# A change to a kernel

A Trainium2 kernel in raw Bass for eight cores. Each change is traced through the code before it is run; then its result is given, and at the end why.

## The inputs

From the reference program:

~~~python
D_MODEL = 1024
BATCH = 32
SEQ = 2048
DEPTH = 2
DEC_BATCH = 16
DEC_SEQ = 32
D_MIX = D_MODEL
W_A = D_MIX // 2
W_B = D_MIX - W_A
H_A = 8
DH_A = W_A // H_A
A_CHUNK = 128
CONV_K = 31
CONV_STATE = CONV_K - 1
D_IN = 3 * W_A + 3 * W_B
ALPHA = (2 * DEPTH) ** 0.25
BETA = (8 * DEPTH) ** -0.25
LN_EPS = 1e-5
def setup_inputs(seed: int = 0) -> dict:
    key = jax.random.key(seed)
    ks = jax.random.split(key, 16)
    f32 = jnp.float32
    nrm = lambda k, s: jax.random.normal(k, s, dtype=f32)
    return {
        "x_prompt": nrm(ks[0], (BATCH, SEQ, D_MODEL)),
        "x_sample": nrm(ks[1], (DEC_BATCH, DEC_SEQ, D_MODEL)),
        "cache_conv": 0.5 * nrm(ks[2], (DEPTH, DEC_BATCH, CONV_STATE, W_B)),
        "w_in": nrm(ks[3], (DEPTH, D_MODEL, D_IN)) * D_MODEL ** -0.5,
        "a_ln_g": 1.0 + 0.02 * nrm(ks[4], (DEPTH, W_A)),
        "a_ln_b": 0.02 * nrm(ks[5], (DEPTH, W_A)),
        "a_ws": nrm(ks[6], (DEPTH, H_A, A_CHUNK, A_CHUNK)) * (0.5 * A_CHUNK ** -0.5),
        "a_bias": 1.0 + 0.02 * nrm(ks[7], (DEPTH, H_A, A_CHUNK)),
        "b_conv_w": nrm(ks[8], (DEPTH, CONV_K, W_B)) * CONV_K ** -0.5,
        "b_conv_b": 0.02 * nrm(ks[9], (DEPTH, W_B)),
        "b_ln_g": 1.0 + 0.02 * nrm(ks[10], (DEPTH, W_B)),
        "b_ln_b": 0.02 * nrm(ks[11], (DEPTH, W_B)),
        "w_out": nrm(ks[12], (DEPTH, D_MIX, D_MODEL)) * (D_MIX ** -0.5 * BETA),
        "post_ln_g": 1.0 + 0.02 * nrm(ks[13], (DEPTH, D_MODEL)),
        "post_ln_b": 0.02 * nrm(ks[14], (DEPTH, D_MODEL)),
    }
~~~

## The kernel

This version passes the check below. Parts that the changes do not touch are left out, as marked.

~~~python
import contextlib
import numpy as np
import concourse.bass as bass
import concourse.mybir as mybir
from concourse.bass_utils import run_bass_kernel_spmd
F32 = mybir.dt.float32
BF16 = mybir.dt.bfloat16
I32 = mybir.dt.int32
AF = mybir.ActivationFunctionType
ALU = mybir.AluOpType
NCORES = 8
D = 1024
DEPTH = 2
SEQ = 2048
DEC_SEQ = 32
WA = 512
CONV_K = 31
HIST = 30
ALPHA = float((2 * DEPTH) ** 0.25)
LN_EPS = 1e-5
TT = 512
NBANK = 8
WBLOCKS = {"bg": 2048, "bv": 1536, "gb": 2560, "v": 512, "u": 0, "ga": 1024, "o0": 0, "o1": 512}
WNAMES = list(WBLOCKS)
class Unit:
    def __init__(self, n, layer, tile, first, last, sample, nj, pt, row0, segs, seqs):
        self.n, self.layer, self.tile = n, layer, tile
        self.first, self.last, self.sample = first, last, sample
        self.nj, self.pt, self.row0, self.segs, self.seqs = nj, pt, row0, segs, seqs
        self.T = sum(k for _, k in segs)
class Ring:
    def __init__(self, size):
        self.size, self.uses, self.at, self.emptied = size, [], {}, {"A": 0, "D": 0}
    def add(self, key, eng):
        self.emptied[eng] += 1
        self.at[key] = len(self.uses)
        self.uses.append((eng, self.emptied[eng]))
    def buf(self, key):
        return self.at[key] % self.size
    def full(self, key):
        return self.at[key] + 1
    def empty(self, key):
        return self.uses[self.at[key]][1]
    def before(self, key):
        i = self.at[key] - self.size
        return self.uses[i] if i >= 0 else None
def build_nc(n_seq=4, seq_len=SEQ, n_samp=2):
    assert seq_len % TT == 0
    nc = bass.Bass("TRN2", target_bir_lowering=False)
    dr = lambda name, shape, dt=F32, kind="ExternalInput": nc.dram_tensor(name, shape, dt, kind=kind).ap()
    tiles_per_seq = seq_len // TT
    n_tiles = n_seq * tiles_per_seq
    NS = n_samp * DEC_SEQ
    NTOK = n_tiles * TT + NS
# ... lines 55 to 77 left out
    units = []
    for l in range(DEPTH):
        for t in range(n_tiles + 1):
# ... lines 81 to 83 left out
            if t < n_tiles:
                units.append(Unit(len(units), l, t, t % tiles_per_seq == 0, t % tiles_per_seq == tiles_per_seq - 1,
                                  False, 4, 128, t * TT, [(0, TT)], [t // tiles_per_seq]))
    NU = len(units)
    LU = NU // DEPTH
    of_tile = {un.tile: un for un in units[:LU]}
    J, SB, CV = [0], [0], [0]
    CH = [[0] for _ in range(4)]
    for un in units:
        J.append(J[-1] + un.nj)
        SB.append(SB[-1] + 16 * 16)
        CV.append(CV[-1] + (len(un.segs) if un.last else 0))
        for j in range(4):
            CH[j].append(CH[j][-1] + (1 if j < un.nj else 0))
    LASTS = [0]
    TL = [0]
    for un in units:
        TL.append(TL[-1] + int(not un.sample))
        LASTS.append(LASTS[-1] + int(un.last))
    pb = Ring(NBANK)
    def ring_out(p):
        for i in range(2 * p.nj):
            pb.add((p.n, "out", i), "D")
    def ring_sample(un):
        n = un.n
        for kind, cnt in [("bg", 4), ("bv", 4), ("gb", 4), ("v", un.nj), ("u", 4), ("ga", 4)]:
            for m in range(cnt):
                pb.add((n, kind, m), "D" if kind == "bv" else "A")
        ring_out(units[n - 1])
        for kind, cnt in [("conv", 4), ("sgu", 4)]:
            for m in range(cnt):
                pb.add((n, kind, m), "D" if kind == "sgu" else "A")
        pb.add((n, "mean", 0), "A")
        pb.add((n, "sq", 0), "D")
    for un in units:
# ... lines 119 to 162 left out
    with es:
        sb = lambda name, shape, dt=F32: es.enter_context(nc.sbuf_tensor(name, shape, dt))
        sem = lambda name: es.enter_context(nc.semaphore("s_" + name))
        s_grp = sem("grp")
        s_ev = {"A": sem("ev_act"), "D": sem("ev_dve")}
# ... lines 168 to 173 left out
        s_pg = sem("pg")
# ... lines 175 to 182 left out
        s_w = {b: sem("w_" + b) for b in WNAMES}
# ... lines 184 to 187 left out
        s_xload = [sem(f"xload{i}") for i in range(4)]
# ... lines 189 to 192 left out
        s_sb = sem("sb")
# ... lines 194 to 206 left out
        s_rn = sem("rn")
# ... lines 208 to 218 left out
        W = {b: sb("w_" + b, [128, 8, 512], BF16) for b in WNAMES}
        xT = [sb(f"xT{i}", [128, 8, TT], BF16) for i in range(2)]
        yT = sb("yT", [128, 8, TT], BF16)
        xres = [sb(f"xres{i}", [128, D]) for i in range(4)]
# ... lines 223 to 229 left out
        csq = sb("csq", [128, 4, TT])
# ... lines 231 to 237 left out
        pst = sb("pst", [128, 4, 2, 2])
# ... lines 239 to 265 left out
        def b_tanh(un, m):
            return rstd_b[:, 64 * m:64 * m + un.T] if un.sample else tmpa[m][:, 0:un.T]
        def b_gb(un, m):
            return rstd_b[:, 256 + 64 * m:256 + 64 * m + un.T] if un.sample else sgb[:, m, 0:un.T]
        def b_v(un, j):
            return mean_sb[:un.pt, :] if un.sample else tmpa[j][:un.pt, :]
        def b_u(un, m):
            return vnx[:, 64 * m:64 * m + un.T] if un.sample else tTt[:, m, 0:un.T]
        def b_ga(un, m):
            return vnx[:, 256 + 64 * m:256 + 64 * m + un.T] if un.sample else tmpa[m][:, 0:un.T]
        def b_sgu(un, m):
            return tmpd[m][:, 64:64 + un.T] if un.sample else tmpd[m][:, 0:un.T]
        banks = [es.enter_context(nc.psum_tensor(f"pb{i}", [128, 512], F32)) for i in range(NBANK)]
        bank = lambda key: banks[pb.buf(key)]
        def views(un):
            if un.sample:
                return a2T[:, :, 0:128].rearrange("p m (s c) -> p m s c", c=64), Sb
            return a2T[:, :, :].unsqueeze(2), Sb
        def xT_ready(n):
            if n < LU:
                return s_xT[n % 2], 16 * (n // 2 + 1)
            return s_xTt[n % 2], 16 * len([i for i in range(LU, n + 1) if i % 2 == n % 2])
        def pe_free(e, key):
            if pb.before(key):
                eng, c = pb.before(key)
                e.wait_ge(s_ev[eng], c)
        def pe_in_block(e, un, kind):
            x = xT[un.n % 2]
            if un.n == LU:
                e.wait_ge(s_w[kind], 16 if kind == "bg" else 32)
            elif un.n == 0 and kind != "bg":
                e.wait_ge(s_w[kind], 16)
            for m in range(4):
                if un.n == 0 and kind == "bg" and m % 2 == 0:
# ... lines 300 to 302 left out
                for k in range(8):
                    ins = e.matmul(bank(key)[:, 0:un.T], lhsT=W[kind][:, k, 128 * m:128 * m + 128], rhs=x[:, k, 0:un.T],
                                   start=(k == 0), stop=(k == 7))
                ins.then_inc(s_grp, 1)
        def pe_v(e, un):
            x = xT[un.n % 2]
            if un.n % LU == 0:
                e.wait_ge(s_w["v"], 16 * (un.layer + 1))
            for j in range(un.nj):
                key = (un.n, "v", j)
                pe_free(e, key)
                for k in range(8):
                    ins = e.matmul(bank(key)[:un.pt, :], lhsT=x[:, k, 128 * j:128 * j + un.pt], rhs=W["v"][:, k, :],
                                   start=(k == 0), stop=(k == 7))
                ins.then_inc(s_grp, 1)
        def pe_conv(e, un):
            a2v, Sv = views(un)
            if un.n % LU == 0:
                e.wait_ge(s_wst, un.layer + 1)
            e.wait_ge(s_sb, SB[un.n + 1])
            for m in range(4):
                key = (un.n, "conv", m)
                pe_free(e, key)
                for mm in range(8):
                    for g in range(4):
# ... lines 328 to 334 left out
                        ins = e.matmul(out, lhsT=Wst[:, 4 * m + g, mm, :], rhs=rhs, start=(mm == 0), stop=(mm == 7),
                                       tile_position=(0, 32 * g))
                ins.then_inc(s_grp, 1)
        def pe_stats(e, un):
            for b, kind in enumerate(["mean", "sq"]):
                key = (un.n, kind, 0)
                pe_free(e, key)
                e.wait_ge(s_cadd, 6 * un.n + 5 + b)
                e.matmul(bank(key)[:, 0:un.T], lhsT=onesb[:], rhs=csum[:, b, 0:un.T], start=True, stop=True).then_inc(s_grp, 1)
        def pe_bias(e):
            for l in range(DEPTH):
                key = ("bt", l)
                pe_free(e, key)
                e.wait_ge(s_wmk, l + 1)
                e.wait_ge(s_vbb, l + 1)
                for m in range(4):
                    for hh in range(2):
                        h = 2 * m + hh
                        ins = e.matmul(bank(key)[64 * hh:64 * hh + 64, 128 * m:128 * m + 128], lhsT=vbb[l][:, 64 * h:64 * h + 64],
                                       rhs=WmT[l][:, h, :], start=True, stop=True, tile_position=(0, 64 * hh))
                ins.then_inc(s_grp, 1)
        def pe_sgu(e, un):
            l = un.layer
# ... lines 358 to 360 left out
            for m in range(4):
# ... lines 362 to 369 left out
                else:
                    for j in range(un.nj):
                        for hh in range(2):
                            h = 2 * m + hh
                            ins = e.matmul(bank(key)[64 * hh:64 * hh + 64, 128 * j:128 * j + 128],
                                           lhsT=vn[:, j, 64 * h:64 * h + 64], rhs=WmT[l][:, h, :], start=True, stop=True,
                                           tile_position=(0, 64 * hh))
                ins.then_inc(s_grp, 1)
        def pe_out(e, un):
            if un.n % LU == 0:
                e.wait_ge(s_w["o0"], 16 * (un.layer + 1))
                e.wait_ge(s_w["o1"], 16 * (un.layer + 1))
            e.wait_ge(s_ya, 4 * un.n + 4)
            e.wait_ge(s_yb, 4 * un.n + 4)
            for j in range(un.nj):
                for n2 in range(2):
                    key = (un.n, "out", 2 * j + n2)
                    pe_free(e, key)
                    for k in range(8):
                        ins = e.matmul(bank(key)[:un.pt, :], lhsT=yT[:, k, 128 * j:128 * j + un.pt],
                                       rhs=W["o0" if n2 == 0 else "o1"][:, k, :], start=(k == 0), stop=(k == 7))
                    ins.then_inc(s_grp, 1)
        def pe_program(e):
            e.wait_ge(s_set, 4)
# ... lines 394 to 432 left out
        def act_cs(e, un):
            n, l, T = un.n, un.layer, un.T
            for m in range(4):
                e.wait_ge(s_cn, 8 * n + 2 * m + 2)
                e.activation(out=cT[:, m, 0:T], in_=cT[:, m, 0:T], func=AF.Silu, scale=bgc(l, m),
                             bias=bbc(l, m)).then_inc(s_cs, 1)
        def act_out(e, un):
            n, PT = un.n, un.pt
            for j in range(un.nj):
                for n2 in range(2):
                    key = (n, "out", 2 * j + n2)
                    e.wait_ge(s_ev["D"], pb.empty(key))
                    if J[n] + j:
                        e.wait_ge(s_sq, 2 * (J[n] + j) + n2 - 1)
                    e.activation(out=junk[:PT, n2, :], in_=xres[j][:PT, 512 * n2:512 * n2 + 512], func=AF.Square,
                                 accum_out=pst[:PT, j, 1, n2:n2 + 1]).then_inc(s_sq, 1)
        def act_bg(e, un):
            n, T = un.n, un.T
            for m in range(4):
                key = (n, "bg", m)
                e.wait_ge(s_grp, pb.full(key))
                if un.sample:
                    e.wait_ge(s_cn, 8 * n)
                elif n:
                    e.wait_ge(s_um, 4 * (n - 1) + m + 1)
                e.activation(out=b_tanh(un, m), in_=bank(key)[:, 0:T], func=AF.Tanh, scale=0.5).then_inc(s_ev["A"], 1)
        def act_gb(e, un):
            n, T = un.n, un.T
            if n and not un.sample:
                e.wait_ge(s_yb, 4 * n)
            for m in range(4):
                key = (n, "gb", m)
                e.wait_ge(s_grp, pb.full(key))
                e.activation(out=b_gb(un, m), in_=bank(key)[:, 0:T], func=AF.Silu).then_inc(s_ev["A"], 1)
        def act_conv(e, un):
            n, l, T = un.n, un.layer, un.T
            if n:
                e.wait_ge(s_ya, 4 * n)
                e.wait_ge(s_yb, 4 * n)
            else:
                e.wait_ge(s_vec, 16)
            for m in range(4):
                key = (n, "conv", m)
                e.wait_ge(s_grp, pb.full(key))
                e.activation(out=cT[:, m, 0:T], in_=bank(key)[:, 0:T], func=AF.Identity, bias=cbc(l, m), scale=1.0)
                e.activation(out=csq[:, m, 0:T], in_=bank(key)[:, 0:T], func=AF.Square, bias=cbc(l, m),
                             scale=1.0).then_inc(s_ev["A"], 1)
        def act_mean(e, un):
            n, T = un.n, un.T
            key = (n, "mean", 0)
            e.wait_ge(s_grp, pb.full(key))
            if n:
                e.wait_ge(s_sq, 2 * J[n])
            e.copy(out=mean_sb[:, 0:T], in_=bank(key)[:, 0:T])
            e.activation(out=nt_a[:, 0:T], in_=bank(key)[:, 0:T], func=AF.Square).then_inc(s_ev["A"], 1)
        def act_std(e, un):
            n, T = un.n, un.T
            e.wait_ge(s_ev["D"], pb.empty((n, "sq", 0)))
            e.activation(out=rstd_b[:, 0:T], in_=nt_a[:, 0:T], func=AF.Sqrt).then_inc(s_std, 1)
        def act_v(e, un):
            n, PT = un.n, un.pt
            e.wait_ge(s_ev["D"], pb.empty((n, "bv", 3)))
            for j in range(un.nj):
                key = (n, "v", j)
                e.wait_ge(s_grp, pb.full(key))
                e.activation(out=b_v(un, j), in_=bank(key)[:PT, :], func=AF.Gelu).then_inc(s_ev["A"], 1)
        def act_u(e, un):
            n, T = un.n, un.T
            if n and units[n - 1].sample:
                e.wait_ge(s_ovs, 16 * (un.layer + 1))
            for m in range(4):
                key = (n, "u", m)
                e.wait_ge(s_grp, pb.full(key))
                e.activation(out=b_u(un, m), in_=bank(key)[:, 0:T], func=AF.Gelu).then_inc(s_ev["A"], 1)
        def act_vn(e, un):
            n, l, PT = un.n, un.layer, un.pt
            e.wait_ge(s_vsh, n + 1)
            for j in range(un.nj):
                e.activation(out=vn[:PT, j, :], in_=b_v(un, j), func=AF.Identity, scale=sm1[:PT, j:j + 1],
                             bias=sm4[:PT, j:j + 1]).then_inc(s_vn, 1)
        def act_nav(e, un):
            PT = un.pt
            e.wait_ge(s_ya, 4 * un.n)
            e.activation(out=ostage, in_=b_v(un, 0), func=AF.Identity, scale=sm1[:PT, 0:1],
                         bias=sm4[:PT, 0:1]).then_inc(s_vf, 1)
            e.wait_ge(s_vf, un.layer + 1)
        def act_ga(e, un):
            n, T = un.n, un.T
            e.wait_ge(s_vn, J[n + 1])
            for m in range(4):
                key = (n, "ga", m)
                e.wait_ge(s_grp, pb.full(key))
                e.activation(out=b_ga(un, m), in_=bank(key)[:, 0:T], func=AF.Silu).then_inc(s_ev["A"], 1)
        def act_unit(e, un):
            n = un.n
            act_bg(e, un)
            act_gb(e, un)
            if un.sample:
# ... lines 531 to 535 left out
                act_out(e, units[n - 1])
                act_conv(e, un)
                act_nav(e, un)
                act_mean(e, un)
                act_cs(e, un)
                return
            if n:
                act_out(e, units[n - 1])
                if units[n - 1].sample:
                    act_v(e, un)
                    act_conv(e, un)
                    act_u(e, un)
                    act_vn(e, un)
                    act_mean(e, un)
                    act_std(e, un)
                else:
                    act_conv(e, un)
                    act_v(e, un)
                    act_mean(e, un)
                    act_std(e, un)
                    act_u(e, un)
                    act_vn(e, un)
                act_ga(e, un)
            else:
                act_v(e, un)
                act_u(e, un)
                act_vn(e, un)
# ... lines 563 to 568 left out
        def act_program(e):
            for un in units:
                act_unit(e, un)
            act_out(e, units[-1])
        def dve_wst(e, l):
            e.scalar_tensor_tensor(
                out=Wst[:].rearrange("p g m c -> p (g m) c"),
                in0=wTt[:, l].rearrange("p g m -> p (g m)").unsqueeze(2).broadcast_to([128, 128, 32]), scalar=0.5,
                in1=i32m[:].unsqueeze(1).broadcast_to([128, 128, 32]), op0=ALU.mult, op1=ALU.mult).then_inc(s_wst, 1)
        def dve_prologue(e):
            e.memset(onesb[:], 1.0 / 512.0).then_inc(s_set, 1)
            e.memset(a2T[:], 0.0).then_inc(s_set, 1)
            e.memset(WmTs[0][:], 0.0).then_inc(s_set, 1)
            e.memset(WmTs[1][:], 0.0).then_inc(s_set, 1)
            e.wait_ge(s_cw, 16 * 2)
            dve_wst(e, 0)
            e.wait_ge(s_tril, 16)
            e.tensor_copy(out=trilb[:], in_=tril_f).then_inc(s_trb, 1)
        def dve_bias_operands(e):
            e.wait_ge(s_trb, 1)
            e.wait_ge(s_avb, 16 * DEPTH)
            for l in range(DEPTH):
                e.tensor_copy(out=vbb[l], in_=avb_f[l]).then_inc(s_vbb, 1)
            e.wait_ge(s_wm, 16 * DEPTH)
            for l in range(DEPTH):
                e.tensor_tensor(out=WmT[l][:], in0=WmT[l][:], in1=trilb[:].unsqueeze(1).broadcast_to([128, 8, 128]),
                                op=ALU.mult).then_inc(s_wmk, 1)
        def dve_bias(e):
            for l in range(DEPTH):
                key = ("bt", l)
                e.wait_ge(s_bt0, 16 * 2 * DEPTH)
                e.wait_ge(s_grp, pb.full(key))
                e.tensor_tensor(out=Bt[l][:], in0=bank(key)[:, :].rearrange("p (m q) -> p m q", q=128), in1=Bt[l][:],
                                op=ALU.add).then_inc(s_ev["D"], 1)
            e.wait_ge(s_ev["D"], pb.empty(("bt", DEPTH - 1)))
        def dve_yb(e, un):
            n, T = un.n, un.T
            for m in range(4):
                e.wait_ge(s_cs, 4 * n + m + 1)
                e.tensor_tensor(out=yT[:, 4 + m, 0:T], in0=cT[:, m, 0:T], in1=b_gb(un, m), op=ALU.mult).then_inc(s_yb, 1)
        def dve_norm(e, un, j):
            n, PT = un.n, un.pt
            xr = xres[j]
            e.wait_ge(s_ps, J[n] + j + 1)
            e.scalar_tensor_tensor(out=xr[:PT, :], in0=xr[:PT, :], scalar=psc[:PT, j, 0:1], in1=pg[:PT, :],
                                   op0=ALU.subtract, op1=ALU.mult).then_inc(s_wb, 1)
            e.wait_ge(s_wb, J[n] + j + 1)
            e.scalar_tensor_tensor(out=xr[:PT, :], in0=xr[:PT, :], scalar=prs[:PT, j:j + 1], in1=pbb[:PT, :],
                                   op0=ALU.mult, op1=ALU.add).then_inc(s_xo, 1)
        def dve_out(e, un, nxt=None):
            n, PT = un.n, un.pt
            for j in range(un.nj):
                for n2 in range(2):
                    key = (n, "out", 2 * j + n2)
                    e.wait_ge(s_grp, pb.full(key))
                    if n2 == 0:
                        e.wait_ge(s_xload[j], 16 * CH[j][n + 1])
                    e.scalar_tensor_tensor(out=xres[j][:PT, 512 * n2:512 * n2 + 512], in0=xres[j][:PT, 512 * n2:512 * n2 + 512],
                                           scalar=ALPHA, in1=bank(key)[:PT, :], op0=ALU.mult, op1=ALU.add,
                                           accum_out=pst[:PT, j, 0, n2:n2 + 1]).then_inc(s_ev["D"], 1)
                if j == 0 and n % LU == 0:
                    e.wait_ge(s_pg, 16 * 2 * (un.layer + 1))
                if j:
                    dve_norm(e, un, j - 1)
            if nxt is not None:
                dve_csum(e, nxt)
            dve_norm(e, un, un.nj - 1)
        def dve_nav(e, un):
            l = un.layer
            e.wait_ge(s_avl, 16 * 2 * (l + 1))
            e.wait_ge(s_vf, l + 1)
            e.tensor_tensor(out=ostage, in0=ostage, in1=avg_s, op=ALU.mult).then_inc(s_vfd, 1)
            e.wait_ge(s_vfd, 2 * l + 1)
            e.tensor_tensor(out=ostage, in0=ostage, in1=avb_s, op=ALU.add).then_inc(s_vfd, 1)
        def dve_bv(e, un):
            n, segs = un.n, un.segs
            a2v, Sv = views(un)
            e.wait_ge(s_hist, n + 1)
            if un.last and CV[n]:
                e.wait_ge(s_ocs, 16 * CV[n])
            for m in range(4):
                key = (n, "bv", m)
                e.wait_ge(s_ev["A"], pb.empty((n, "bg", m)))
                e.wait_ge(s_grp, pb.full(key))
                for s, (c0, w) in enumerate(segs):
                    ins = e.scalar_tensor_tensor(out=a2v[:, m, s, HIST:HIST + w], in0=b_tanh(un, m)[:, c0:c0 + w], scalar=1.0,
                                                 in1=bank(key)[:, c0:c0 + w], op0=ALU.add, op1=ALU.mult)
                if un.last:
                    for s, (c0, w) in enumerate(segs):
                        ins = e.scalar_tensor_tensor(out=alast[:, m, s, :], in0=b_tanh(un, m)[:, c0 + w - 32:c0 + w], scalar=1.0,
                                                     in1=bank(key)[:, c0 + w - 32:c0 + w], op0=ALU.add, op1=ALU.mult)
                ins.then_inc(s_ev["D"], 1)
        def dve_csum(e, un):
            n, T = un.n, un.T
            c = lambda m: cT[:, m, 0:T]
            q = lambda m: csq[:, m, 0:T]
            acc = rstd_b[:, 0:T]
            a0 = 6 * n
            e.wait_ge(s_ev["A"], pb.empty((n, "conv", 1)))
            e.tensor_tensor(out=acc, in0=c(0), in1=c(1), op=ALU.add).then_inc(s_cadd, 1)
            e.tensor_tensor(out=q(0), in0=q(0), in1=q(1), op=ALU.add).then_inc(s_cadd, 1)
            e.wait_ge(s_ev["A"], pb.empty((n, "conv", 2)))
            e.wait_ge(s_cadd, a0 + 2)
            e.tensor_tensor(out=acc, in0=acc, in1=c(2), op=ALU.add).then_inc(s_cadd, 1)
            e.tensor_tensor(out=q(0), in0=q(0), in1=q(2), op=ALU.add).then_inc(s_cadd, 1)
            e.wait_ge(s_ev["A"], pb.empty((n, "conv", 3)))
            e.wait_ge(s_cadd, a0 + 4)
            e.tensor_tensor(out=csum[:, 0, 0:T], in0=acc, in1=c(3), op=ALU.add).then_inc(s_cadd, 1)
            e.tensor_tensor(out=csum[:, 1, 0:T], in0=q(0), in1=q(3), op=ALU.add).then_inc(s_cadd, 1)
        def dve_var(e, un):
            n, T = un.n, un.T
            key = (n, "sq", 0)
            e.wait_ge(s_ev["A"], pb.empty((n, "mean", 0)))
            e.wait_ge(s_grp, pb.full(key))
            e.scalar_tensor_tensor(out=nt_a[:, 0:T], in0=bank(key)[:, 0:T], scalar=LN_EPS, in1=nt_a[:, 0:T],
                                   op0=ALU.add, op1=ALU.subtract).then_inc(s_ev["D"], 1)
        def dve_recip(e, un):
            e.wait_ge(s_std, TL[un.n + 1])
            e.reciprocal(out=rstd_b[:, 0:un.T], in_=rstd_b[:, 0:un.T]).then_inc(s_rs, 1)
        def dve_newton(e, un):
            n, T = un.n, un.T
            key = (n, "sq", 0)
            x, y = nt_a[:, 0:T], rstd_b[:, 0:T]
            ta, xh = tmpd[0][:, 0:T], tmpd[2][:, 0:T]
            r0 = 9 * un.layer
            e.wait_ge(s_ev["D"], pb.empty(key))
            e.tensor_scalar(out=y.bitcast(I32), in0=x.bitcast(I32), scalar1=1, scalar2=None,
                            op0=ALU.arith_shift_right).then_inc(s_rn, 1)
            e.wait_ge(s_rn, r0 + 1)
            e.tensor_scalar(out=y.bitcast(I32), in0=y.bitcast(I32), scalar1=-1, scalar2=0x5f3759df, op0=ALU.mult,
                            op1=ALU.add).then_inc(s_rn, 1)
            e.tensor_scalar(out=xh, in0=x, scalar1=-0.5, scalar2=None, op0=ALU.mult).then_inc(s_rn, 1)
            for it in range(2):
                e.wait_ge(s_rn, r0 + 3 * it + 3)
                e.tensor_tensor(out=ta, in0=y, in1=y, op=ALU.mult).then_inc(s_rn, 1)
                e.wait_ge(s_rn, r0 + 3 * it + 4)
                e.tensor_tensor(out=ta, in0=ta, in1=xh, op=ALU.mult).then_inc(s_rn, 1)
                e.wait_ge(s_rn, r0 + 3 * it + 5)
                e.scalar_tensor_tensor(out=y, in0=ta, scalar=1.5, in1=y, op0=ALU.add, op1=ALU.mult).then_inc(s_rn, 1)
        def dve_vbn(e, un):
            n, nj, PT = un.n, un.nj, un.pt
            for j in range(nj):
                e.wait_ge(s_ev["A"], pb.empty((n, "v", j)))
                e.bn_stats(out=st6v[:PT, j, :], in_=b_v(un, j)).then_inc(s_bn, 1)
                e.wait_ge(s_bn, J[n] + j + 1)
                e.bn_aggr(out=mv[:PT, j, :], in_=st6v[:PT, j, :]).then_inc(s_mv, 1)
        def dve_vshift(e, un):
            n, nj, PT = un.n, un.nj, un.pt
            e.wait_ge(s_vrs, n + 1)
            e.wait_ge(s_mv, J[n + 1])
            e.scalar_tensor_tensor(out=sm4[:PT, 0:nj], in0=mv[:PT, 0:nj, 0], scalar=-1.0, in1=sm1[:PT, 0:nj],
                                   op0=ALU.mult, op1=ALU.mult).then_inc(s_vsh, 1)
        def dve_cnorm(e, un):
            n, T = un.n, un.T
            if un.sample:
                e.wait_ge(s_rn, 9 * un.layer + 9)
            else:
                e.wait_ge(s_rs, TL[n + 1])
            for m in range(4):
                e.tensor_tensor(out=cT[:, m, 0:T], in0=cT[:, m, 0:T], in1=mean_sb[:, 0:T], op=ALU.subtract).then_inc(s_cn, 1)
                e.wait_ge(s_cn, 8 * n + 2 * m + 1)
                e.tensor_tensor(out=cT[:, m, 0:T], in0=cT[:, m, 0:T], in1=rstd_b[:, 0:T], op=ALU.mult).then_inc(s_cn, 1)
        def dve_sgu(e, un):
            n, l, T = un.n, un.layer, un.T
            lc = un.segs[0][1] if un.sample else 128
            for m in range(4):
                key = (n, "sgu", m)
                e.wait_ge(s_grp, pb.full(key))
                e.scalar_tensor_tensor(
                    out=b_sgu(un, m).rearrange("p (c q) -> p c q", q=lc),
                    in0=bank(key)[:, 0:T].rearrange("p (c q) -> p c q", q=lc), scalar=agc(l, m),
                    in1=Bt[l][:, m, 0:lc].unsqueeze(1).broadcast_to([128, T // lc, lc]), op0=ALU.mult,
                    op1=ALU.add).then_inc(s_ev["D"], 1)
        def dve_program(e):
            dve_prologue(e)
            for un in units:
                n = un.n
                if n == LU:
                    e.wait_ge(s_grp, pb.full((n - 1, "conv", 3)))
                    dve_wst(e, 1)
                dve_bv(e, un)
                if un.sample:
                    dve_yb(e, units[n - 1])
                    dve_vbn(e, un)
                    dve_vshift(e, un)
                    dve_out(e, units[n - 1], un)
                    dve_sgu(e, un)
                    dve_var(e, un)
                    dve_newton(e, un)
                    dve_cnorm(e, un)
                    dve_yb(e, un)
                    dve_nav(e, un)
                    continue
                if n and units[n - 1].sample:
                    dve_out(e, units[n - 1])
                    dve_vbn(e, un)
                    dve_vshift(e, un)
                    dve_csum(e, un)
                    dve_var(e, un)
                elif n:
                    dve_out(e, units[n - 1], un)
                    dve_vbn(e, un)
                    dve_var(e, un)
                    dve_vshift(e, un)
                else:
                    dve_vbn(e, un)
                    dve_vshift(e, un)
                    dve_bias_operands(e)
                    dve_csum(e, un)
                    dve_bias(e)
                    dve_var(e, un)
                dve_recip(e, un)
                dve_cnorm(e, un)
                dve_sgu(e, un)
                if n + 1 == NU or not units[n + 1].sample:
                    dve_yb(e, un)
            dve_out(e, units[-1])
        def pool_weight(e, l, b):
            if l:
                last = {"o0": ("out", 2 * units[LU - 1].nj - 2), "o1": ("out", 2 * units[LU - 1].nj - 1),
                        "v": ("v", units[LU - 1].nj - 1)}.get(b, (b, 3))
                e.wait_ge(s_grp, pb.full((LU - 1,) + last))
            e.dma_start(out=W[b][:], in_=wb[l, WNAMES.index(b)]).then_inc(s_w[b], 16)
        def pool_xT(e, n):
            un = units[n]
            if n >= 2:
                e.wait_ge(s_grp, pb.full((n - 2, "ga", 3)))
            src = xsT if un.sample else xpT[un.tile]
            e.dma_start(out=xT[n % 2][:, :, 0:un.T], in_=src).then_inc(s_xT[n % 2], 16)
        def pool_hist(e, un):
            n = un.n
            a2v, Sv = views(un)
            if n:
                e.wait_ge(s_sb, SB[n])
            else:
                e.wait_ge(s_set, 4)
            if un.sample:
                e.wait_ge(s_cch, 16)
                e.tensor_scalar(out=a2v[:, :, :, 0:HIST], in0=chs[:, un.layer], scalar1=2.0, scalar2=None,
                                op0=ALU.mult).then_inc(s_hist, 1)
            elif un.first:
                e.memset(a2T[:, :, 0:HIST], 0.0).then_inc(s_hist, 1)
            else:
                e.tensor_copy(out=a2T[:, :, 0:HIST], in_=a2T[:, :, TT:TT + HIST]).then_inc(s_hist, 1)
        def pool_out(e, un):
            n, PT = un.n, un.pt
            for j in range(un.nj):
                c0 = 5 * (J[n] + j)
                e.wait_ge(s_ev["D"], pb.empty((n, "out", 2 * j + 1)))
                e.wait_ge(s_sq, 2 * (J[n] + j) + 2)
                e.tensor_tensor(out=psc[:PT, j, 0:2], in0=pst[:PT, j, :, 0], in1=pst[:PT, j, :, 1], op=ALU.add).then_inc(s_pc, 1)
                e.wait_ge(s_pc, c0 + 1)
                e.tensor_scalar(out=psc[:PT, j, 0:2], in0=psc[:PT, j, 0:2], scalar1=1.0 / D, scalar2=None,
                                op0=ALU.mult).then_inc(s_pc, 1)
                e.wait_ge(s_pc, c0 + 2)
                e.tensor_tensor(out=psc[:PT, j, 2:3], in0=psc[:PT, j, 0:1], in1=psc[:PT, j, 0:1], op=ALU.mult).then_inc(s_pc, 1)
                e.wait_ge(s_pc, c0 + 3)
                e.tensor_scalar(out=psc[:PT, j, 3:4], in0=psc[:PT, j, 1:2], scalar1=LN_EPS, scalar2=None,
                                op0=ALU.add).then_inc(s_pc, 1)
                e.wait_ge(s_pc, c0 + 4)
                e.tensor_tensor(out=psc[:PT, j, 3:4], in0=psc[:PT, j, 3:4], in1=psc[:PT, j, 2:3],
                                op=ALU.subtract).then_inc(s_pc, 1)
                e.wait_ge(s_pc, c0 + 5)
                e.tensor_tensor(out=prs[:PT, j:j + 1], in0=psc[:PT, j, 3:4], in1=mhalf[:PT, 0:1], op=ALU.pow).then_inc(s_ps, 1)
            if n == LU - 2:
                e.wait_ge(s_sb, SB[LU])
                pool_weight(e, 1, "bg")
                pool_weight(e, 1, "bv")
                pool_weight(e, 1, "gb")
            if un.layer == 0:
                for j in range(un.nj):
                    e.wait_ge(s_xo, J[n] + j + 1)
                    r = un.row0 + 128 * j
                    e.dma_start(out=x1b[r:r + PT, :], in_=xres[j][:PT, :]).then_inc(s_xbst[j], 16)
        def pool_vrstd(e, un):
            n, nj, PT = un.n, un.nj, un.pt
            e.wait_ge(s_mv, J[n + 1])
            if n:
                e.wait_ge(s_vn, J[n])
                if units[n - 1].sample:
                    e.wait_ge(s_vf, un.layer + 1)
            e.tensor_scalar(out=sm0[:PT, 0:nj], in0=mv[:PT, 0:nj, 1], scalar1=LN_EPS, scalar2=None,
                            op0=ALU.add).then_inc(s_veps, 1)
            e.wait_ge(s_veps, n + 1)
            e.tensor_tensor(out=sm1[:PT, 0:nj], in0=sm0[:PT, 0:nj], in1=mhalf[:PT, 0:nj], op=ALU.pow).then_inc(s_vrs, 1)
        def pool_um(e, un):
            for m in range(4):
                e.wait_ge(s_ev["A"], pb.empty((un.n, "ga", m)))
                e.tensor_tensor(out=b_u(un, m), in0=b_u(un, m), in1=b_ga(un, m), op=ALU.mult).then_inc(s_um, 1)
        def pool_ya(e, un):
            n, T = un.n, un.T
            for m in range(4):
                e.wait_ge(s_ev["D"], pb.empty((n, "sgu", m)))
                e.wait_ge(s_um, 4 * n + m + 1)
                e.tensor_tensor(out=yT[:, m, 0:T], in0=b_sgu(un, m), in1=b_u(un, m), op=ALU.mult).then_inc(s_ya, 1)
        def pool_program(e):
            src = xsT if units[0].sample else xpT[units[0].tile]
            e.dma_start(out=xT[0][:, 0:4, 0:units[0].T], in_=src[:, 0:4, :]).then_inc(s_xTh, 16)
            e.dma_start(out=xT[0][:, 4:8, 0:units[0].T], in_=src[:, 4:8, :]).then_inc(s_xT[0], 16)
            for h in range(2):
                e.dma_start(out=W["bg"][:, :, 256 * h:256 * h + 256],
                            in_=wb[0, 0][:, :, 256 * h:256 * h + 256]).then_inc(s_w0[h], 16)
            pool_weight(e, 0, "bv")
            e.memset(mhalf[:], -0.5).then_inc(s_mh, 1)
            pool_hist(e, units[0])
            pool_weight(e, 0, "gb")
            pool_weight(e, 0, "v")
            pool_weight(e, 0, "u")
            e.wait_ge(s_mh, 1)
            for un in units:
                n = un.n
                if n == 0:
                    e.wait_ge(s_sb, SB[1])
                    pool_weight(e, 0, "ga")
                    for l in range(DEPTH):
                        e.dma_start(out=WmT[l][:], in_=a_wsT[l]).then_inc(s_wm, 16)
                if n + 1 < LU:
                    pool_xT(e, n + 1)
                if n == 0:
                    pool_weight(e, 0, "o0")
                    pool_weight(e, 0, "o1")
                if un.sample:
                    pool_vrstd(e, un)
                    pool_um(e, un)
                if n:
                    pool_out(e, units[n - 1])
                if n + 1 < NU:
                    if un.last:
                        e.wait_ge(s_ev["D"], pb.empty((n, "bv", 3)))
                        ns = len(un.segs)
                        e.tensor_scalar(out=alast[:, :, 0:ns, :], in0=alast[:, :, 0:ns, :], scalar1=0.5, scalar2=None,
                                        op0=ALU.mult).then_inc(s_al, 1)
                    pool_hist(e, units[n + 1])
                elif un.last:
                    e.wait_ge(s_ev["D"], pb.empty((n, "bv", 3)))
                    ns = len(un.segs)
                    e.tensor_scalar(out=alast[:, :, 0:ns, :], in0=alast[:, :, 0:ns, :], scalar1=0.5, scalar2=None,
                                    op0=ALU.mult).then_inc(s_al, 1)
                if n == LU:
                    pool_weight(e, 1, "o0")
                    pool_weight(e, 1, "o1")
                if not un.sample:
                    pool_vrstd(e, un)
                    if n == LU - 1:
                        pool_weight(e, 1, "v")
                        pool_weight(e, 1, "u")
                        pool_weight(e, 1, "ga")
                    pool_um(e, un)
                pool_ya(e, un)
            pool_out(e, units[-1])
        def sp_prologue(e):
            e.dma_start(out=wTt[:], in_=convw).then_inc(s_cw, 16)
            e.dma_start(out=i32m[:], in_=c_i32).then_inc(s_cw, 16)
            e.dma_start(out=tril_f, in_=c_tril).then_inc(s_tril, 16)
            e.dma_start(out=cvec[:], in_=chvec).then_inc(s_vec, 16)
        def sp_params0(e):
            for l in range(DEPTH):
                e.dma_start(out=avb_f[l], in_=a_ln_b[l].partition_broadcast(128)).then_inc(s_avb, 16)
            for l in range(DEPTH):
                for hh in range(2):
                    e.dma_start(out=Bt[l][64 * hh:64 * hh + 64, :, :],
                                in_=a_bias[l, hh].rearrange("m q -> (m q)").partition_broadcast(64)
                                .rearrange("p (m q) -> p m q", q=128)).then_inc(s_bt0, 16)
            e.dma_start(out=chs[:], in_=cch).then_inc(s_cch, 16)
        def sp_params(e, l):
            e.dma_start(out=pg[:], in_=post_ln_g[l].partition_broadcast(128)).then_inc(s_pg, 16)
            e.dma_start(out=pbb[:], in_=post_ln_b[l].partition_broadcast(128)).then_inc(s_pg, 16)
        def sp_xT(e, n):
            un, src = units[n], of_tile[units[n].tile]
            e.wait_ge(s_grp, pb.full((n - 2, "ga", 3)))
            for j in range(src.nj):
                e.wait_ge(s_xbst[j], 16 * CH[j][src.n + 1])
            e.dma_start_transpose(out=xT[n % 2][:, :, 0:un.T], in_=x1b[un.row0:un.row0 + un.T, :]).then_inc(s_xTt[n % 2], 16)
        def sp_shuffle(e, un):
            n, segs = un.n, un.segs
            ncol = 124 if un.sample else TT + 28
            e.wait_ge(s_ev["D"], pb.empty((n, "bv", 3)))
            if n:
                e.wait_ge(s_grp, pb.full((n - 1, "conv", 3)))
            for s in range(4):
                for q in range(4):
                    e.dma_start(out=Sb[32 * s:32 * s + 32, :, 0:ncol].rearrange("p (m f) c -> p m f c", f=4)[:, :, q, :],
                                in_=a2T[32 * q:32 * q + 32, :, s:s + ncol]).then_inc(s_sb, 16)
            if un.sample:
                e.wait_ge(s_ya, 4 * n)
                e.dma_start(out=avg_s, in_=a_ln_g[un.layer].partition_broadcast(NS)).then_inc(s_avl, 16)
                e.dma_start(out=avb_s, in_=a_ln_b[un.layer].partition_broadcast(NS)).then_inc(s_avl, 16)
        def sp_store(e, un):
            n, PT = un.n, un.pt
            for j in range(un.nj):
# ... lines 959 to 964 left out
                else:
                    dst = yp[r:r + PT, :]
                e.dma_start(out=dst, in_=xres[j][:PT, :]).then_inc(s_xst[j], 16)
            if un.sample:
                e.wait_ge(s_vfd, 2 * un.layer + 2)
                e.dma_start(out=nav[un.layer], in_=ostage).then_inc(s_ovs, 16)
        def sp_xload(e, un):
            n, PT = un.n, un.pt
            for j in range(un.nj):
                r = un.row0 + 128 * j
                if CH[j][n]:
                    e.wait_ge(s_xst[j], 16 * CH[j][n])
                    e.wait_ge(s_xbst[j], 16 * CH[j][min(n, LU)])
                if un.layer == 0:
                    src = xs if un.sample else xp[r:r + PT, :]
                else:
                    e.wait_ge(s_xst[j], 16 * CH[j][of_tile[un.tile].n + 1])
                    src = x1f[r:r + PT, :]
                e.dma_start(out=xres[j][:PT, :], in_=src).then_inc(s_xload[j], 16)
        def sp_program(e):
            sp_prologue(e)
            for un in units:
                n = un.n
                sp_shuffle(e, un)
                if n == 0:
                    sp_params0(e)
                if LU <= n + 1 < NU:
                    sp_xT(e, n + 1)
                if n:
                    sp_store(e, units[n - 1])
                if n == 0:
                    sp_params(e, 0)
                    for l in range(DEPTH):
                        e.wait_ge(s_wmk, l + 1)
                        for s2 in range(2):
                            e.dma_start(out=WmTs[l][32 * s2:32 * s2 + 32, s2, :, :],
                                        in_=WmT[l][0:32, :, 0:32]).then_inc(s_wmts, 16)
                if n == LU:
                    sp_params(e, 1)
                sp_xload(e, un)
# ... lines 1005 to 1010 left out
            for j in range(4):
                e.wait_ge(s_xst[j], 16 * CH[j][NU])
            e.wait_ge(s_ocs, 16 * CV[NU])
            e.wait_ge(s_ovs, 16 * DEPTH)
# ... lines 1015 to 1017 left out
                def _(e):
                    pe_program(e)
                @block.scalar
                def _(e):
                    act_program(e)
                @block.vector
                def _(e):
                    dve_program(e)
                @block.gpsimd
                def _(e):
                    pool_program(e)
                @block.sync
                def _(e):
                    sp_program(e)
    return nc
_CONSTS = None
def _consts():
    global _CONSTS
    if _CONSTS is None:
        k = np.arange(128)
        _CONSTS = {
            "c_tril": (k[:, None] <= k[None, :]).astype(np.float32),
            "c_i32": (k[:, None] % 32 == np.arange(32)[None, :]).astype(np.float32),
        }
    return _CONSTS
_NC_CACHE = {}
def kernel(x_prompt, x_sample, cache_conv, w_in, a_ln_g, a_ln_b, a_ws, a_bias, b_conv_w, b_conv_b,
# ... lines 1045 to 1063 left out
    key = (n_seq, seq_len, n_samp)
    if key not in _NC_CACHE:
# ... lines 1066 to 1080 left out
    R = res.results
# ... lines 1082 to 1090 left out
~~~

## The check

Each version is built for the chip and then run in the instruction-level simulator with its race detector on. The run must end, and the outputs must be finite and agree with the reference within bounds. A version can fail by a data race, a semaphore race, a deadlock, NaN or inf, wrong values, a read of memory that it has not written, or a refusal by the build. The simulator fills memory that was never written with NaN and refuses most reads of bytes that still belong to an earlier tile.

## Change 1, to the kernel above

~~~diff
--- before.py
+++ after.py
@@ -96,9 +96,11 @@
         for j in range(4):
             CH[j].append(CH[j][-1] + (1 if j < un.nj else 0))
     LASTS = [0]
-    TL = [0]
+    TL, NL = [0], [0]
     for un in units:
-        TL.append(TL[-1] + int(not un.sample))
+        un.newton = un.sample or (un.n > 0 and units[un.n - 1].sample)
+        TL.append(TL[-1] + int(not un.newton))
+        NL.append(NL[-1] + int(un.newton))
         LASTS.append(LASTS[-1] + int(un.last))
     pb = Ring(NBANK)
     def ring_out(p):
@@ -545,9 +547,8 @@
                     act_v(e, un)
                     act_conv(e, un)
                     act_u(e, un)
+                    act_mean(e, un)
                     act_vn(e, un)
-                    act_mean(e, un)
-                    act_std(e, un)
                 else:
                     act_conv(e, un)
                     act_v(e, un)
@@ -615,19 +616,22 @@
             e.wait_ge(s_wb, J[n] + j + 1)
             e.scalar_tensor_tensor(out=xr[:PT, :], in0=xr[:PT, :], scalar=prs[:PT, j:j + 1], in1=pbb[:PT, :],
                                    op0=ALU.mult, op1=ALU.add).then_inc(s_xo, 1)
+        def dve_resid(e, un, j):
+            n, PT = un.n, un.pt
+            for n2 in range(2):
+                key = (n, "out", 2 * j + n2)
+                e.wait_ge(s_grp, pb.full(key))
+                if n2 == 0:
+                    e.wait_ge(s_xload[j], 16 * CH[j][n + 1])
+                e.scalar_tensor_tensor(out=xres[j][:PT, 512 * n2:512 * n2 + 512], in0=xres[j][:PT, 512 * n2:512 * n2 + 512],
+                                       scalar=ALPHA, in1=bank(key)[:PT, :], op0=ALU.mult, op1=ALU.add,
+                                       accum_out=pst[:PT, j, 0, n2:n2 + 1]).then_inc(s_ev["D"], 1)
+            if j == 0 and n % LU == 0:
+                e.wait_ge(s_pg, 16 * 2 * (un.layer + 1))
         def dve_out(e, un, nxt=None):
             n, PT = un.n, un.pt
             for j in range(un.nj):
-                for n2 in range(2):
-                    key = (n, "out", 2 * j + n2)
-                    e.wait_ge(s_grp, pb.full(key))
-                    if n2 == 0:
-                        e.wait_ge(s_xload[j], 16 * CH[j][n + 1])
-                    e.scalar_tensor_tensor(out=xres[j][:PT, 512 * n2:512 * n2 + 512], in0=xres[j][:PT, 512 * n2:512 * n2 + 512],
-                                           scalar=ALPHA, in1=bank(key)[:PT, :], op0=ALU.mult, op1=ALU.add,
-                                           accum_out=pst[:PT, j, 0, n2:n2 + 1]).then_inc(s_ev["D"], 1)
-                if j == 0 and n % LU == 0:
-                    e.wait_ge(s_pg, 16 * 2 * (un.layer + 1))
+                dve_resid(e, un, j)
                 if j:
                     dve_norm(e, un, j - 1)
             if nxt is not None:
@@ -690,7 +694,7 @@
             key = (n, "sq", 0)
             x, y = nt_a[:, 0:T], rstd_b[:, 0:T]
             ta, xh = tmpd[0][:, 0:T], tmpd[2][:, 0:T]
-            r0 = 9 * un.layer
+            r0 = 9 * NL[un.n]
             e.wait_ge(s_ev["D"], pb.empty(key))
             e.tensor_scalar(out=y.bitcast(I32), in0=x.bitcast(I32), scalar1=1, scalar2=None,
                             op0=ALU.arith_shift_right).then_inc(s_rn, 1)
@@ -720,8 +724,8 @@
                                    op0=ALU.mult, op1=ALU.mult).then_inc(s_vsh, 1)
         def dve_cnorm(e, un):
             n, T = un.n, un.T
-            if un.sample:
-                e.wait_ge(s_rn, 9 * un.layer + 9)
+            if un.newton:
+                e.wait_ge(s_rn, 9 * NL[n + 1])
             else:
                 e.wait_ge(s_rs, TL[n + 1])
             for m in range(4):
@@ -731,6 +735,8 @@
         def dve_sgu(e, un):
             n, l, T = un.n, un.layer, un.T
             lc = un.segs[0][1] if un.sample else 128
+            if un.newton and not un.sample:
+                e.wait_ge(s_rn, 9 * NL[n + 1])
             for m in range(4):
                 key = (n, "sgu", m)
                 e.wait_ge(s_grp, pb.full(key))
@@ -748,38 +754,53 @@
                     dve_wst(e, 1)
                 dve_bv(e, un)
                 if un.sample:
-                    dve_yb(e, units[n - 1])
+                    p = units[n - 1]
+                    dve_yb(e, p)
                     dve_vbn(e, un)
                     dve_vshift(e, un)
-                    dve_out(e, units[n - 1], un)
+                    dve_resid(e, p, 0)
+                    dve_resid(e, p, 1)
+                    dve_norm(e, p, 0)
+                    dve_resid(e, p, 2)
+                    dve_resid(e, p, 3)
+                    dve_csum(e, un)
                     dve_sgu(e, un)
                     dve_var(e, un)
                     dve_newton(e, un)
                     dve_cnorm(e, un)
+                    dve_norm(e, p, 1)
                     dve_yb(e, un)
+                    dve_norm(e, p, 2)
+                    dve_norm(e, p, 3)
                     dve_nav(e, un)
                     continue
-                if n and units[n - 1].sample:
-                    dve_out(e, units[n - 1])
-                    dve_vbn(e, un)
-                    dve_vshift(e, un)
-                    dve_csum(e, un)
-                    dve_var(e, un)
-                elif n:
-                    dve_out(e, units[n - 1], un)
-                    dve_vbn(e, un)
-                    dve_var(e, un)
-                    dve_vshift(e, un)
-                else:
+                if n == 0:
                     dve_vbn(e, un)
                     dve_vshift(e, un)
                     dve_bias_operands(e)
                     dve_csum(e, un)
                     dve_bias(e)
                     dve_var(e, un)
-                dve_recip(e, un)
-                dve_cnorm(e, un)
-                dve_sgu(e, un)
+                    dve_sgu(e, un)
+                    dve_recip(e, un)
+                    dve_cnorm(e, un)
+                elif units[n - 1].sample:
+                    dve_out(e, units[n - 1])
+                    dve_vbn(e, un)
+                    dve_vshift(e, un)
+                    dve_csum(e, un)
+                    dve_var(e, un)
+                    dve_newton(e, un)
+                    dve_sgu(e, un)
+                    dve_cnorm(e, un)
+                else:
+                    dve_out(e, units[n - 1], un)
+                    dve_vbn(e, un)
+                    dve_var(e, un)
+                    dve_vshift(e, un)
+                    dve_recip(e, un)
+                    dve_cnorm(e, un)
+                    dve_sgu(e, un)
                 if n + 1 == NU or not units[n + 1].sample:
                     dve_yb(e, un)
             dve_out(e, units[-1])
@@ -830,11 +851,8 @@
                                 op=ALU.subtract).then_inc(s_pc, 1)
                 e.wait_ge(s_pc, c0 + 5)
                 e.tensor_tensor(out=prs[:PT, j:j + 1], in0=psc[:PT, j, 3:4], in1=mhalf[:PT, 0:1], op=ALU.pow).then_inc(s_ps, 1)
-            if n == LU - 2:
-                e.wait_ge(s_sb, SB[LU])
-                pool_weight(e, 1, "bg")
-                pool_weight(e, 1, "bv")
-                pool_weight(e, 1, "gb")
+        def pool_x1b(e, un):
+            n, PT = un.n, un.pt
             if un.layer == 0:
                 for j in range(un.nj):
                     e.wait_ge(s_xo, J[n] + j + 1)
@@ -878,8 +896,9 @@
             for un in units:
                 n = un.n
                 if n == 0:
+                    e.wait_ge(s_w["u"], 16)
+                    pool_weight(e, 0, "ga")
                     e.wait_ge(s_sb, SB[1])
-                    pool_weight(e, 0, "ga")
                     for l in range(DEPTH):
                         e.dma_start(out=WmT[l][:], in_=a_wsT[l]).then_inc(s_wm, 16)
                 if n + 1 < LU:
@@ -890,6 +909,14 @@
                 if un.sample:
                     pool_vrstd(e, un)
                     pool_um(e, un)
+                if n == LU - 1:
+                    e.wait_ge(s_sb, SB[LU])
+                    for b in ["bg", "bv", "gb"]:
+                        pool_weight(e, 1, b)
+                if n == LU:
+                    e.wait_ge(s_sb, SB[LU + 1])
+                    for b in ["v", "u", "ga"]:
+                        pool_weight(e, 1, b)
                 if n:
                     pool_out(e, units[n - 1])
                 if n + 1 < NU:
@@ -904,15 +931,14 @@
                     ns = len(un.segs)
                     e.tensor_scalar(out=alast[:, :, 0:ns, :], in0=alast[:, :, 0:ns, :], scalar1=0.5, scalar2=None,
                                     op0=ALU.mult).then_inc(s_al, 1)
+                if not un.sample:
+                    pool_vrstd(e, un)
+                if n:
+                    pool_x1b(e, units[n - 1])
                 if n == LU:
                     pool_weight(e, 1, "o0")
                     pool_weight(e, 1, "o1")
                 if not un.sample:
-                    pool_vrstd(e, un)
-                    if n == LU - 1:
-                        pool_weight(e, 1, "v")
-                        pool_weight(e, 1, "u")
-                        pool_weight(e, 1, "ga")
                     pool_um(e, un)
                 pool_ya(e, un)
             pool_out(e, units[-1])
@@ -987,6 +1013,7 @@
                 n = un.n
                 sp_shuffle(e, un)
                 if n == 0:
+                    e.wait_ge(s_w["ga"], 16)
                     sp_params0(e)
                 if LU <= n + 1 < NU:
                     sp_xT(e, n + 1)
~~~

### Trace

1. The hunks, in order.
 - Unit setup: adds `un.newton` and `NL`, and narrows `TL` to units without Newton.
 - `act_unit`: after a sample unit, `act_mean` precedes `act_vn`, and `act_std` goes.
 - `dve_resid` is split out of `dve_out`.
 - `dve_newton` and `dve_cnorm` use `NL` on `s_rn`.
 - `dve_sgu` gains an `s_rn` wait.
 - `dve_program`: reorders the sample unit (norms 1 to 3 of `p` move late), unit 0 (`dve_sgu` before `dve_recip`) and the unit after a sample (Newton, `dve_sgu`, `dve_cnorm`).
 - Pool: the layer-1 bg, bv, gb and v, u, ga loads move ahead of `pool_out`, `pool_x1b` moves after `pool_hist` and `pool_vrstd`, and "ga" waits on `s_w["u"]`.
 - SP waits on `s_w["ga"]` before `sp_params0`.

2. Counts. LU = 17 for 16 tiles plus one sample. The old code loads v, u, ga under `not un.sample` at `n == LU - 1`, and the first unit takes the `n == 0` path, so layer 0's sample lies inside the layer. Newton units are the sample and its successor in layer 0, and the sample, the last unit, in layer 1. One Newton makes 3 + 2*3 = 9 increments. The bases `r0 = 9 * NL[un.n]` are 0, 9, 18, and `dve_cnorm` waits 9, 18, 27. `act_std` and `dve_recip` run for the other units, matching `TL`. Lines 563-568, unit 0's ACT tail, are left out; the old `TL` already counted unit 0, so its `act_std` is implied.

3. Does `s_ev` still count in ring order? After a sample, the D order is bv, out, sq, sgu both before and after the change. The A order is v, conv, u, mean, ga, because `act_vn` increments only `s_vn`. Unit 0 keeps bt, sq, sgu, and the sample keeps bv, out, sgu, sq. Every `pb.empty` value still names the right event.

4. Could `act_mean` ahead of `act_vn` deadlock? PE would have to issue sgu, which needs vn, before mean. The ring list for these units is left out, but `pb.full` is a ring index and the passing DVE empties sq before sgu, so sq precedes sgu in the ring. `pe_stats` issues mean and sq together and needs only `s_cadd`, which `dve_csum` raises after `dve_vshift`. No cycle.

5. Newton at width 512 writes `tmpd[0]` and `tmpd[2]`, from which Pool read the sample's `b_sgu` columns 64 to 128. Is Pool finished? `dve_out(units[n-1])` waits for the out groups, and `pe_out` waits `s_ya, 4 * un.n + 4`. The sample's `pool_ya` has therefore completed. Within the unit, `dve_sgu` overwrites `tmpd` only after `e.wait_ge(s_rn, 9 * NL[n + 1])`.

6. Could `ostage` share these bytes? Its allocation is left out. `dve_var` waits for mean's A event; `act_mean` follows `act_u`, which waits `s_ovs, 16 * (un.layer + 1)`. Newton follows `dve_var`, so the store of `ostage` has finished either way.

7. `nt_a` and `rstd_b`. Newton starts with `e.wait_ge(s_ev["D"], pb.empty(key))`, so the variance is complete. Each step that reads `ta`, `xh` or `y` waits on the preceding count. The next `act_mean` writes `nt_a` after its mean group, which depends on `dve_csum(n+1)`, later on DVE than Newton. If `nt_a` shares `junk`, as the `s_sq` wait suggests, the next `act_out` waits for `dve_resid(n)`, also later. The arithmetic is the operation sequence the sample already used; variance plus 1e-5 suits the seed and two iterations.

8. `dve_sgu` before `dve_cnorm`: does any reader take an sgu event as proof of normalised `cT`? `act_cs` waits `s_cn`, `dve_yb` waits `s_cs`, and a sample's `act_bg` waits `s_cn, 8 * n`. `act_conv` waits both `s_ya` and `s_yb`. In unit 0, `cvec` is covered by `s_vec` through `act_conv` and `dve_csum`, and `Bt` by `dve_bias`. PE's sgu needs nothing from `dve_cnorm`.

9. Sample unit. All four `dve_resid` calls precede `dve_csum`, so `act_mean`'s `s_sq` wait can be met. `dve_norm(e, p, 0)` waits on `pool_out(p)`, fed by resid 0. Norms 1 to 3 follow cnorm and yb, in order, so `s_wb` and `s_xo` still match. They read `prs` and `psc`, which Pool rewrites only after the sample's own resid. `dve_yb(e, un)` writes `yT` after every out group of `p` is full, hence read. `s_avl` is issued in `sp_shuffle`, before SP blocks in the store, so `dve_nav` is reachable.

10. Pool in the sample iteration waits in `pool_x1b(p)` for norm 3 before `pool_ya`. Norm 3 needs `act_cs`, `act_nav` (`s_ya, 4 * n`, met by the previous iteration) and sgu; none needs this unit's `pool_ya`. In an ordinary unit `pool_vrstd(n)` needs `dve_vbn(n)`, which follows `dve_out(n-1)`, so `s_xo` is reached. `sp_xload(n)` needs the `x1b` stores only after `sp_shuffle(n)`, which feeds `pool_hist(n+1)`.

11. Weights at `n == LU - 1` wait for gb of that unit before `pool_out(LU-2)`. Suspicion: norm 0 of LU-2 needs `pool_out`; could gb need norm 0? ACT runs `act_gb` before `act_out`, and `pool_out` needs the `s_sq` from `act_out`. gb was therefore already required before `pool_out` could finish. `SB[LU]` needs only `dve_bv(LU-1)`, ahead of `dve_out` on DVE, plus earlier SP work.

12. At `n == LU`, Pool waits `SB[LU + 1]` before loading v, u, ga. `dve_bv(LU)` needs bg and bv weights, loaded an iteration earlier, `xT` from x1b of unit 0, and `s_um` and `s_hist` from earlier iterations. On PE, v follows conv by ACT's event order, and conv itself waits `s_sb`. The loads also wait for the last groups using the old weights, covering the overwrite.

13. Start-up: `s_w["u"]` and `s_w["ga"]` each receive one DMA of 16 for layer 0. The Trainium skill's DMA page says only the full 16 means all data landed, and 16 is awaited. The second "ga" increment comes after `SB[LU + 1]`, which SP raises after its wait, so the wait is not ambiguous. Pool's "ga" load needs nothing from `sp_params0`.

14. Forecast: no fault found, so a pass is expected. The riskiest new access is full-width Newton's write to `tmpd`, closed by `pe_out`'s `s_ya` wait before it and by the new `s_rn` wait in `dve_sgu` after it. Residual doubt lies in the left-out PE order and buffer aliases.

Verdict before the run: it passes the check (chance of passing: 88 in 100).

### Result

The version passed the check. It also gave the right result on a Trainium2 chip.

## Why change 1 passed

A near version failed with a data race:

~~~text
RaceCondition: Single-core race (core 0)
WRITE(csq) without proper synchronization with prior op READ(csq) which is DVE instruction #530, but this WRITE is only synchronized with DVE instructions through #529.
Prior Instruction I-20347 : DVE TensorScalarPtr out=[dt.float32@rstd_b_set:[[512, 128], [1, 512]]] in=[dt.float32@csq_set:[[2048, 128], [1, 512]], 1.5, dt.float32@rstd_b_set:[[512, 128], [1, 512]]] op0=AluOpType.add reverse0=False op1=AluOpType.mult reverse1=False apply_transpose=False is_tensor_scalar_addr=False is_scalar_tensor_tensor=True is_tensor_tensor_scan=False negate_second_output=False  update:S[s_rn]++1
[cut]
~~~

From that version to this one:

~~~diff
--- before.py
+++ after.py
@@ -736,4 +736,6 @@
             n, l, T = un.n, un.layer, un.T
             lc = un.segs[0][1] if un.sample else 128
+            if un.newton and not un.sample:
+                e.wait_ge(s_rn, 9 * NL[n + 1])
             for m in range(4):
                 key = (n, "sgu", m)
~~~

The place most easily broken is the unit after a sample. Newton now runs there at width 512, and `dve_sgu` follows it directly on the Vector queue, ahead of `dve_cnorm`.

Newton's last instruction reads `ta`, which is `tmpd[0][:, 0:T]`; the first `dve_sgu` write goes to `b_sgu(un, 0)`, the same bytes. Newton's last wait, `e.wait_ge(s_rn, r0 + 3 * it + 5)`, reaches only r0 + 8, so it covers eight of nine instructions. The added `e.wait_ge(s_rn, 9 * NL[n + 1])` covers the ninth before the overwrite.

The near version differs only by lacking that wait. Its message gives the reader: constant 1.5, add then mult, `s_rn` update, output `rstd_b`, which is the closing Newton step, DVE #530. The write is ordered only through #529, the eighth step. The writer is cut, but the one added wait that removed the race stands right before `dve_sgu`'s writes, and of these m = 0 goes to `tmpd[0]`. The message calls the buffer `csq`; `tmpd`'s allocation is left out, so `tmpd[0]` evidently lies in it.

The rule, from the message and the added lines, is that an overwrite on the Vector engine needs a wait or an explicit drain covering the earlier read, even when both are on that one engine. The programming model also says same-engine waits are often required. The near version on a chip: not run.

The trace in hindsight. The forecast was right. Step 5 decided it, by placing `e.wait_ge(s_rn, 9 * NL[n + 1])` between Newton's `tmpd` use and `dve_sgu`; step 14 names that access.

Steps 4, 9 and 11 contain false words. Step 4: `pe_stats` "needs only `s_cadd`"; it also calls `pe_free`, which waits until the bank's earlier use is emptied, and the passing run shows that this wait was met. Step 9: "Norms 1 to 3 follow cnorm and yb"; norm 1 comes after `dve_cnorm` but before `dve_yb(e, un)`, and only norms 2 and 3 follow it. Step 11: `SB[LU]` "needs only dve_bv(LU-1)" plus SP work; `sp_shuffle` also waits for `pb.full((n - 1, "conv", 3))`, already met once DVE has passed `dve_csum` of that unit.

Steps 2, 4, 6 and 7 lean on left-out lines: unit 0's ACT tail, the ring order and the buffer aliases. The pass settles those doubts for the simulator, and the right chip result shows no harm there.

To carry over. When a reorder puts a new writer of a scratch buffer directly after the chain that reads it on the same engine, check that a wait covers the chain's last read, not only its last internal step.
